# A change to a kernel

A Trainium2 kernel in raw Bass. Each change is traced through the code before it is run; then its result is given, and at the end why.

## The inputs

From the reference program:

~~~python
D_MODEL = 1024
BATCH = 1
SEQ = 512
DEPTH = 1
CHUNK = 64
EPS = 1e-6
NEG_INF = -1e30
SSD_EXPAND = 2
D_SSD = SSD_EXPAND * D_MODEL
SSD_HEAD_DIM = 64
SSD_HEADS = D_SSD // SSD_HEAD_DIM
SSD_GROUPS = 4
SSD_STATE = 128
CONV_K = 4
CONV_DIM = D_SSD + 2 * SSD_GROUPS * SSD_STATE
ATTN_HEAD_DIM = 64
ATTN_HEADS = D_MODEL // ATTN_HEAD_DIM
ATTN_KV_HEADS = 4
ROPE_DIM = ATTN_HEAD_DIM // 4
ROPE_THETA = 500000.0
IDX_HEADS = 8
IDX_DIM = 64
DSA_MAX_TOPK = 256
QBLOCK = 128
IN_SIZES = (D_SSD, CONV_DIM, SSD_HEADS,
            ATTN_HEADS * ATTN_HEAD_DIM, ATTN_KV_HEADS * ATTN_HEAD_DIM, ATTN_KV_HEADS * ATTN_HEAD_DIM,
            IDX_HEADS * IDX_DIM, IDX_DIM, IDX_HEADS,
            D_MODEL, D_MODEL)
IN_DIM = sum(IN_SIZES)
PEER_HEADS = 8
PEER_TOPK = 16
N_KEYS = 128
N_EXPERTS = N_KEYS * N_KEYS
PEER_DKEY = 128
PEER_BLOCK = 128
kernel_name = "hybrid_ssd_dsa_peer_adaln_block"
~~~

The reference program's inputs, by name, type and shape:

~~~text
x: float32 [1, 512, 1024]
c: float32 [1, 1024]
positions: int32 [1, 512]
w_ada: float32 [1, 1024, 6144]
b_ada: float32 [1, 6144]
g_norm1: float32 [1, 1024]
g_norm2: float32 [1, 1024]
w_in: float32 [1, 1024, 9320]
conv_w: float32 [1, 4, 3072]
conv_b: float32 [1, 3072]
dt_bias: float32 [1, 32]
a_log: float32 [1, 32]
d_skip: float32 [1, 32]
g_ssd: float32 [1, 2048]
q_norm_g: float32 [1, 64]
k_norm_g: float32 [1, 64]
w_ssd_br: float32 [1, 2048, 1024]
w_attn_br: float32 [1, 1024, 1024]
w_out: float32 [1, 1024, 1024]
w_peer_q: float32 [1, 1024, 1024]
peer_subkeys: float32 [1, 8, 2, 128, 64]
peer_u: float32 [1, 16384, 1024]
peer_v: float32 [1, 16384, 1024]
~~~

## The kernel

This version passes the check below. Parts that the changes do not touch are left out, as marked.

~~~python
from contextlib import ExitStack
import numpy as np
import concourse.bass as bass
from concourse import mybir
P = 128
T, D = 512, 1024
NT, NK = T // P, D // P
CHUNK = 64
EPS = 1e-6
NEG = -1e30
SSD_H, SSD_P, SSD_G, SSD_N = 32, 64, 4, 128
D_SSD = SSD_H * SSD_P
NY = D_SSD // P
NX = (D_SSD + 2 * SSD_G * SSD_N) // P
CONV_K = 4
AH, KVH, DH = 16, 4, 64
IH = 8
TOPK = 128
ROT = 8
ROPE_THETA = 500000.0
PH, PK, NKEYS = 8, 16, 128
C_Z, C_XBC, C_DT = 0, 2048, 5120
C_Q, C_K, C_QI, C_KI, C_G = 5152, 6176, 6688, 7200, 7272
NSMALL = SSD_H + 64 + IH
CW = 512
GT = 8
NG = NKEYS // GT
TC = 32
NTC = T // TC
TWO_PI = 2 * np.pi
# ... lines 31 to 33 left out
MAGIC = 12582912.0
PI_F = 3.1415925
class Steps:
    def __init__(self, eng, sem):
        self.eng, self.sem, self.n, self.off = eng, sem, 0, 0
    def __call__(self, ins):
        ins.then_inc(self.sem, 1)
        self.n += 1
        return ins
    def wait(self):
        self.eng.wait_ge(self.sem, self.n + self.off)
    def enter(self, i, per):
        self.start, self.per, self.off = self.n, per, i * per
    def leave(self, count):
        assert self.n - self.start == self.per, (self.n - self.start, self.per)
        self.n, self.off = self.start + self.per * count, 0
# ... lines 50 to 56 left out
        self.b1 = self.b0 + blocks
        self.p1 = self.p0 + blocks * (units - 1)
# ... lines 59 to 71 left out
def build(nc, A, stop=99):
    F, R, U32, I32 = mybir.dt.float32, mybir.dt.float32r, mybir.dt.uint32, mybir.dt.int32
    ALU, ACT, AX = mybir.AluOpType, mybir.ActivationFunctionType, mybir.AxisListType
    SMALL, QI, KV, Q, XBC, Z, GATES, BR_S, BR_A, OUT, PQ = sections()
    PU0 = PQ.u1
    BASE = 16512
    KB = 1024
    def at(name, shape, dt, kb):
        return nc.alloc_sbuf_tensor_at(name, shape, dt, offset=BASE + int(kb * KB))
    xT = at("xT", [P, NK, T], F, 0)
    hTh = at("hTh", [P, NK, T], R, 16)
    hTl = at("hTl", [P, NK, T], R, 32)
    raw = at("raw", [P, 4, 1024], F, 48)
    whi = at("whi", [P, 2, 1024], R, 64)
    wlo = at("wlo", [P, 2, 1024], R, 72)
# ... lines 87 to 96 left out
    iota = const("iota", [P, P])
# ... lines 98 to 121 left out
    R0 = 88
# ... lines 123 to 182 left out
    pqT = at("pqT", [P, PH, T], F, R0 + 32)
    skbd = at("skbd", [P, PH, 2, NKEYS], F, R0)
    sc = at("sc", [P, PH, 2, NKEYS], F, R0 + 8)
    cand = at("cand", [P, PH, PK, PK], F, R0 + 16)
    eqa = at("eqa", [P, PH, PK, PK], F, R0 + 24)
    v8 = at("v8", [P, PH, 2, PK], F, R0 + 48)
    i8 = at("i8", [P, PH, 2, PK], U32, R0 + 49)
    if8 = at("if8", [P, PH, 2, PK], F, R0 + 50)
    sv = at("sv", [P, PH, PK], F, R0 + 51)
    ci = at("ci", [P, PH, PK], U32, R0 + 51.5)
    cab = at("cab", [P, 2, PH, PK], U32, R0 + 52)
    cabf = at("cabf", [P, 2, PH, PK], F, R0 + 53)
    sel = at("sel", [P, 3, PH * PK], F, R0 + 54)
    gsm = at("gsm", [P, 2, PH], F, R0 + 55.5)
    selT = at("selT", [P, 3, T], F, R0 + 56)
    oh1 = at("oh1", [P, 8, P], F, R0 + 62)
    oh2 = at("oh2", [P, 8, P], F, R0 + 66)
    gst = at("gst", [P, 2, NKEYS, TC], F, R0 + 76)
    acc = at("acc", [P, NK, T], F, R0)
    ach = at("ach", [P, GT, T], R, R0 + 16)
    acl = at("acl", [P, GT, T], R, R0 + 32)
    gel = at("gel", [P, 2, T], F, R0 + 48)
    gac = at("gac", [P, 2, T], F, R0 + 52)
    gg = at("gg", [P, NTC, GT, TC], F, R0 + 60)
    z_d = nc.dram_tensor("z_scratch", (NT, P, D_SSD), F, kind="Internal").ap()
    g_d = nc.dram_tensor("gates_scratch", (16, P, T), F, kind="Internal").ap()
    acs_d = nc.dram_tensor("acs_scratch", (SSD_H, T), F, kind="Internal").ap()
    w_d = nc.dram_tensor("expert_gates_scratch", (NTC, P, NKEYS * TC), F, kind="Internal").ap()
    ctx = ExitStack()
    with ctx:
        bank = [ctx.enter_context(nc.psum_tensor(f"bank{i}", [P, 512], F)) for i in range(8)]
        def sem(name):
            return ctx.enter_context(nc.semaphore(name))
        raw_full = [sem(f"raw_full{i}") for i in range(4)]
# ... lines 217 to 219 left out
        hi_done, lo_done, unit_used = sem("hi_done"), sem("lo_done"), sem("unit_used")
        acc_done, acc_free = sem("acc_done"), sem("acc_free")
# ... lines 222 to 249 left out
        x1_done, sk_in, sc_done = sem("x1_done"), sem("sk_in"), sem("sc_done")
        sc_full, pk_done, sub_done = sem("sc_full"), sem("pk_done"), sem("sub_done")
        gexp_done, sel_ready, selT_tp = sem("gexp_done"), sem("sel_ready"), sem("selT_tp")
        selT_done, oh_made, w_done = sem("selT_done"), sem("oh_made"), sem("w_done")
        w_evac, up_done, gelu_done = sem("w_evac"), sem("up_done"), sem("gelu_done")
        gated, act_hi, act_ready = sem("gated"), sem("act_hi"), sem("act_ready")
        down_done, added, gg_in = sem("down_done"), sem("added"), sem("gg_in")
        out_made, out_done = sem("out_made"), sem("out_done")
        gate_in = [sem(f"gate_in{k}") for k in range(2)]
        w_out = [sem(f"w_out{k}") for k in range(2)]
        block = ctx.enter_context(nc.Block())
        def last_unit_waits(eng, s, b, j):
            if j == 1:
                if not (isinstance(b, int) and s.b0 + b == 0):
                    eng.wait_ge(acc_done, 4 * s.b0 + b * 4)
            else:
                n = s.p0 + b * (s.units - 1) + max(j - 1, 0)
                if not (isinstance(n, int) and n == 0):
                    eng.wait_ge(unit_used, n)
        def src_n(src):
            return int(np.prod(src.shape[1:]))
        def first_units(sp):
            sp.dma_start(raw[:, 0, 0:2 * NSMALL].rearrange("p (a c) -> p a c", a=2),
                         A["w_small"][0:256, :].rearrange("(a p) c -> p a c", a=2)).then_inc(raw_full[0], 16)
        def expert_free(eng, g, n):
            if n in (0, 1):
                if isinstance(g, int) and g == 0:
                    if n == 0:
                        eng.wait_ge(unit_used, PQ.p1)
                    else:
                        eng.wait_ge(acc_done, 4 * PQ.b1)
                else:
                    eng.wait_ge(down_done, g * GT + (n - 1))
            elif n < GT + 2:
                eng.wait_ge(up_done, g * GT + (n - 1))
            else:
                eng.wait_ge(down_done, g * GT + (n - GT - 1))
        BR_S_free0 = BR_S.b0 - Z.blocks - GATES.blocks
        h_pair = (hTh, hTl)
        def out_t(pe, i):
            pe.wait_ge(o_ready, 2 * i + 2)
            for b in range(2):
                if i:
                    pe.wait_ge(attn_ready, 2 * i)
                for f in range(4):
                    ins = pe.transpose(bank[1 + b][:, f * P:(f + 1) * P], otok[:, (4 * b + f) * P:(4 * b + f + 1) * P], ident[:])
                ins.then_inc(ot_done, 1)
        def picks_t(pe, i):
            pe.wait_ge(sel_ready, i + 1)
            if i:
                pe.wait_ge(selT_done, i)
            for e in range(3):
                ins = pe.transpose(bank[4][:, e * P:(e + 1) * P], sel[:, e], ident[:])
            ins.then_inc(selT_tp, 1)
        @block.sync
        def _(sp):
# ... lines 306 to 325 left out
            def load(src, s, b, j):
                u = s.u0 + j + b * s.units
                if not (isinstance(u, int) and u < 4):
                    sp.wait_ge(lo_done, u - 3)
                sp.dma_start(raw[:, j % 4, 0:src_n(src)]
                             .rearrange("p (a c) -> p a c", a=2), src).then_inc(raw_full[j % 4], 16)
            def unit_src(w, c0, n, j):
                return w[256 * j:256 * j + 256, c0:c0 + n].rearrange("(a p) c -> p a c", a=2)
# ... lines 334 to 353 left out
            with sp.Fori(0, NG) as g:
                for n, src in enumerate((A["U"], A["V"])):
                    for j in range(GT):
                        sp.wait_ge(lo_done, PU0 + 2 * GT * g + GT * n + j - 3)
                        sp.dma_start(raw[:, j % 4, :],
                                     src[bass.ds(g * GT + j, 1)].rearrange("o p n -> p (o n)")).then_inc(raw_full[j % 4], 16)
            for m in range(NK):
                sp.wait_ge(out_made, m + 1)
                sp.dma_start(A["out"][m * P:(m + 1) * P, :], xT[:, m, :]).then_inc(out_done, 16)
            sp.wait_ge(out_done, 16 * NK)
        @block.gpsimd
        def _(pool):
# ... lines 366 to 431 left out
            for half in range(2):
                pool.dma_start(skbd[64 * half:64 * half + 64, :, half, :],
                               skv[64 * half:64 * half + 64]).then_inc(sk_in, 16)
            with pool.Fori(0, NTC // 2) as c:
                for k in range(2):
                    pool.wait_ge(w_evac, 16 * c + 8 * k + 8)
                    pool.dma_start(w_d[bass.ds(c * 2 + k, 1)].rearrange("o p n -> p (o n)"),
                                   gst[:, k].rearrange("p e t -> p (e t)")).then_inc(w_out[k], 16)
            for k in range(2):
                pool.wait_ge(w_out[k], 16 * NTC // 2)
            wv = w_d.rearrange("c p (g n) -> p c g n", n=GT * TC)
            pool.dma_start(gg[:].rearrange("p c e t -> p c (e t)"), wv[:, :, 0, :]).then_inc(gg_in, 16)
            with pool.Fori(1, NG) as g:
                pool.wait_ge(gated, GT * g)
                pool.dma_start(gg[:].rearrange("p c e t -> p c (e t)"),
                               wv[:, :, bass.ds(g, 1), :].rearrange("p c o n -> p c (o n)")).then_inc(gg_in, 16)
            pool.wait_ge(gg_in, 16 * NG)
        @block.scalar
        def _(act):
# ... lines 451 to 665 left out
            for i in range(NT):
                for q in range(4):
                    act.wait_ge(sc_done, 4 * i + q + 1)
                    if i:
                        act.wait_ge(pk_done, i)
                    act.activation(sc[:, 2 * q:2 * q + 2].rearrange("p h a n -> p (h a n)"), bank[q][:],
                                   ACT.Copy).then_inc(sc_full, 1)
                act.wait_ge(sub_done, i + 1)
                act.activation(sv[:], sv[:], ACT.Exp).then_inc(gexp_done, 1)
                act.wait_ge(selT_tp, i + 1)
                act.activation(selT[:, :, i * P:(i + 1) * P],
                               bank[4][:, 0:3 * P].rearrange("p (a t) -> p a t", a=3), ACT.Copy).then_inc(selT_done, 1)
            def gate_evac(c, first):
                for k in range(2):
                    if not first:
                        act.wait_ge(w_out[k], c * 16)
                    for q in range(8):
                        n = 8 * k + q
                        act.wait_ge(w_done, c * 16 + (n + 1))
                        act.activation(gst[:, k, :, 4 * q:4 * q + 4].rearrange("p e t -> p t e"),
                                       bank[5 + n % 2][:].rearrange("p (t e) -> p t e", t=4),
                                       ACT.Copy).then_inc(w_evac, 1)
            gate_evac(0, True)
            with act.Fori(1, NTC // 2) as c:
                gate_evac(c, False)
            def expert_hi(g, n):
                act.wait_ge(raw_full[n % 4], 16 * (PU0 // 4 + n // 4 + 1) + g * 64)
                expert_free(act, g, n)
                act.activation(whi[:, n % 2], raw[:, n % 4], ACT.Copy).then_inc(hi_done, 1)
            def group(g, is_last):
                for n in range(2 * GT):
                    if n < 2 * GT - 1:
                        expert_hi(g, n + 1)
                    elif not is_last:
                        expert_hi(g + 1, 0)
                    if n < GT:
                        act.wait_ge(up_done, g * GT + (n + 1))
                        gd = g * GT + (n - 1)
                        if not (isinstance(gd, int) and gd <= 0):
                            act.wait_ge(gated, gd)
                        act.activation(gel[:, n % 2], bank[n % 2][:], ACT.Gelu).then_inc(gelu_done, 1)
                        act.wait_ge(gated, g * GT + (n + 1))
                        if not (isinstance(g, int) and g == 0):
                            act.wait_ge(down_done, g * GT)
                        act.activation(ach[:, n], gac[:, n % 2], ACT.Copy).then_inc(act_hi, 1)
            group(0, False)
            with act.Fori(1, NG - 1) as g:
                group(g, False)
            group(NG - 1, True)
        @block.vector
        def _(dve):
            step = Steps(dve, dve_step)
            def do(ins):
                step(ins)
                step.wait()
            def lo(s, b, j):
                dve.wait_ge(hi_done, s.u0 + j + 1 + b * s.units)
                n = 2 * NSMALL if s is SMALL else 1024
                dve.tensor_tensor(wlo[:, j % 2, 0:n], raw[:, j % 4, 0:n], whi[:, j % 2, 0:n].bitcast(F),
                                  ALU.subtract).then_inc(lo_done, 1)
# ... lines 726 to 962 left out
            def bc(x, n=SSD_P):
                return x.unsqueeze(2).to_broadcast([P, x.shape[1], n])
# ... lines 965 to 1090 left out
            dve.wait_ge(hi_done, PU0 + 1)
            dve.tensor_tensor(wlo[:, 0], raw[:, 0], whi[:, 0].bitcast(F), ALU.subtract).then_inc(lo_done, 1)
            for i in range(NT):
                dve.wait_ge(sc_full, 4 * i + 4)
                for h in range(PH):
                    for e in range(2):
                        row = sc[:, h, e]
# ... lines 1098 to 1104 left out
                dve.sem_inc(pk_done, 1)
# ... lines 1106 to 1139 left out
                dve.tensor_tensor(sel[:, 2].rearrange("p (h k) -> p h k", k=PK), sv[:],
                                  gsm[:, 1].unsqueeze(2).to_broadcast([P, PH, PK]), ALU.mult).then_inc(sel_ready, 1)
                dve.wait_ge(sel_ready, i + 1)
            dve.wait_ge(selT_done, NT)
            def onehots(c, first):
                sT = selT[:].rearrange("p a t -> p (a t)")
                for n in range(2 * TC):
                    r = n % 8
                    if n % 4 == 0 and not (first and n < 8):
                        dve.wait_ge(w_done, c * 16 + (n // 4 - 1))
                    t = c * 64 + n
                    step(dve.tensor_scalar(oh1[:, r], iota[:], sT[:, bass.ds(t, 1)],
                                           sT[:, bass.ds(t + 2 * T, 1)], ALU.is_equal, ALU.mult))
                    ins = dve.tensor_scalar(oh2[:, r], iota[:], sT[:, bass.ds(t + T, 1)], None, ALU.is_equal)
                    if n % 4 == 3:
                        ins.then_inc(oh_made, 1)
                    else:
                        step(ins)
# ... lines 1158 to 1160 left out
            step.n += (NTC // 2 - 2) * (2 * TC + 3 * TC // 2)
            do(dve.memset(acc[:], 0.0))
            def expert_lo(g, n):
                dve.wait_ge(hi_done, PU0 + n + 1 + g * (2 * GT))
                dve.tensor_tensor(wlo[:, n % 2], raw[:, n % 4], whi[:, n % 2].bitcast(F), ALU.subtract).then_inc(lo_done, 1)
            def group(g, is_last):
                for n in range(2 * GT):
                    if n < 2 * GT - 1:
                        expert_lo(g, n + 1)
                    elif not is_last:
                        expert_lo(g + 1, 0)
                    if n < GT:
                        if n == 0:
                            dve.wait_ge(gg_in, 16 + g * 16)
                        dve.wait_ge(gelu_done, g * GT + (n + 1))
                        if not (isinstance(g, int) and g == 0 and n < 2):
                            dve.wait_ge(act_ready, g * GT + (n - 1))
                        dve.tensor_tensor(gac[:, n % 2].rearrange("p (c t) -> p c t", t=TC),
                                          gel[:, n % 2].rearrange("p (c t) -> p c t", t=TC),
                                          gg[:, :, n, :], ALU.mult).then_inc(gated, 1)
                        dve.wait_ge(act_hi, g * GT + (n + 1))
                        dve.tensor_tensor(acl[:, n], gac[:, n % 2], ach[:, n].bitcast(F), ALU.subtract).then_inc(act_ready, 1)
                    else:
                        m = n - GT
                        dve.wait_ge(down_done, g * GT + (m + 1))
                        if not (isinstance(g, int) and g == 0):
                            dve.wait_ge(added, g * GT + (m - GT + 1))
                        dve.tensor_tensor(acc[:, m], acc[:, m], bank[2 + m % 2][:], ALU.add).then_inc(added, 1)
            group(0, False)
            with dve.Fori(1, NG - 1) as g:
                group(g, False)
            group(NG - 1, True)
            for m in range(NK):
                dve.wait_ge(added, GT * (NG - 1) + m + 1)
                dve.scalar_tensor_tensor(xT[:, m], acc[:, m], mod[:, 40 + m:41 + m], xT[:, m], ALU.mult,
                                         ALU.add).then_inc(out_made, 1)
        @block.tensor
        def _(pe):
# ... lines 1199 to 1401 left out
            pe.wait_ge(sk_in, 32)
            pe.wait_ge(acc_free, 4 * (PQ.b1 - 8))
            for i in range(NT):
                for q in range(4):
                    if i:
                        pe.wait_ge(sc_full, 4 * (i - 1) + q + 1)
                    for h in range(2):
                        hh = 2 * q + h
                        ins = pe.matmul(bank[q][:, 256 * h:256 * h + 256], pqT[:, hh, i * P:(i + 1) * P],
                                        skbd[:, hh].rearrange("p a n -> p (a n)"), start=True, stop=True)
                    ins.then_inc(sc_done, 1)
                if i:
                    picks_t(pe, i - 1)
            picks_t(pe, NT - 1)
            def gate_tiles(c, first):
                for n in range(16):
                    pe.wait_ge(oh_made, c * 16 + (n + 1))
                    if not (first and n < 2):
                        pe.wait_ge(w_evac, c * 16 + (n - 1))
                    for q in range(4):
                        r = (4 * n + q) % 8
                        ins = pe.matmul(bank[5 + n % 2][:, q * P:(q + 1) * P], oh2[:, r], oh1[:, r], start=True, stop=True)
                    ins.then_inc(w_done, 1)
            gate_tiles(0, True)
            with pe.Fori(1, NTC // 2) as c:
                gate_tiles(c, False)
            def group(g, first):
                for n in range(2 * GT):
                    pe.wait_ge(lo_done, PU0 + n + 1 + g * (2 * GT))
                    up = n < GT
                    o = bank[n % 2] if up else bank[2 + n % 2]
                    if up and not (first and n < 2):
                        pe.wait_ge(gelu_done, g * GT + (n - 1))
                    if not up and not (first and n < GT + 2):
                        pe.wait_ge(added, g * GT + (n - GT - 1))
                    for k in range(NK):
                        if n == GT:
                            pe.wait_ge(act_ready, g * GT + (k + 1))
                        wh, wl = whi[:, n % 2, k * P:(k + 1) * P], wlo[:, n % 2, k * P:(k + 1) * P]
                        xh, xl = (hTh[:, k], hTl[:, k]) if up else (ach[:, k], acl[:, k])
                        for q, (x, y) in enumerate(((wh, xh), (wh, xl), (wl, xh))):
                            ins = pe.matmul(o[:], x, y, start=(k == 0 and q == 0), stop=(k == NK - 1 and q == 2))
                    ins.then_inc(up_done if up else down_done, 1)
            group(0, True)
            with pe.Fori(1, NG) as g:
                group(g, False)
IN_NAMES = ("xT", "cT", "pos", "w_ada", "b_ada", "g1", "g2", "w_in", "w_small", "conv_w", "conv_b", "dt_bias",
# ... lines 1449 to 1467 left out
def kernel(**inputs):
# ... lines 1469 to 1472 left out
    aps = {n: nc.dram_tensor(n, arrays[n].shape, mybir.dt.from_np(arrays[n].dtype), kind="ExternalInput").ap()
           for n in IN_NAMES}
    aps["out"] = nc.dram_tensor("out", (D, T), mybir.dt.float32, kind="ExternalOutput").ap()
# ... lines 1476 to 1479 left out
~~~

## The check

Each version is built for the chip and then run in the instruction-level simulator with its race detector on. The run must end, and the outputs must be finite and agree with the reference within bounds. A version can fail by a data race, a semaphore race, a deadlock, NaN or inf, wrong values, a read of memory that it has not written, or a refusal by the build. The simulator fills memory that was never written with NaN and refuses most reads of bytes that still belong to an earlier tile.

## Change 1, to the kernel above

~~~diff
--- before.py
+++ after.py
@@ -27,6 +27,12 @@
 NG = NKEYS // GT
 TC = 32
 NTC = T // TC
+NUP = NKEYS
+ROUTE = 16
+GATE0 = NT * ROUTE
+GATE1 = GATE0 + 4
+TAIL0 = GATE1 + T // 16
+TAIL1 = TAIL0 + 16
 TWO_PI = 2 * np.pi
 C1 = 6.28125
 C2 = float(np.float32(int((TWO_PI - C1) * 2 ** 21) / 2 ** 21))
@@ -181,32 +187,34 @@
     hf2 = at("hf2", [P, NK, T], F, R0 + 16)
     rms2 = at("rms2", [P, 2, T], F, R0 + 64)
     pqT = at("pqT", [P, PH, T], F, R0 + 32)
-    skbd = at("skbd", [P, PH, 2, NKEYS], F, R0)
-    sc = at("sc", [P, PH, 2, NKEYS], F, R0 + 8)
-    cand = at("cand", [P, PH, PK, PK], F, R0 + 16)
-    eqa = at("eqa", [P, PH, PK, PK], F, R0 + 24)
-    v8 = at("v8", [P, PH, 2, PK], F, R0 + 48)
-    i8 = at("i8", [P, PH, 2, PK], U32, R0 + 49)
-    if8 = at("if8", [P, PH, 2, PK], F, R0 + 50)
-    sv = at("sv", [P, PH, PK], F, R0 + 51)
-    ci = at("ci", [P, PH, PK], U32, R0 + 51.5)
-    cab = at("cab", [P, 2, PH, PK], U32, R0 + 52)
-    cabf = at("cabf", [P, 2, PH, PK], F, R0 + 53)
-    sel = at("sel", [P, 3, PH * PK], F, R0 + 54)
-    gsm = at("gsm", [P, 2, PH], F, R0 + 55.5)
-    selT = at("selT", [P, 3, T], F, R0 + 56)
-    oh1 = at("oh1", [P, 8, P], F, R0 + 62)
-    oh2 = at("oh2", [P, 8, P], F, R0 + 66)
-    gst = at("gst", [P, 2, NKEYS, TC], F, R0 + 76)
+    sc = at("sc", [P, NT, PH, 2, NKEYS], F, R0)
+    skbd = at("skbd", [P, PH, 2, NKEYS], F, R0 + 48)
+    cand = at("cand", [P, PH, PK, PK], F, R0 + 56)
+    eqa = at("eqa", [P, PH, PK, PK], F, R0 + 64)
+    v8 = at("v8", [P, PH, 2, PK], F, R0 + 72)
+    i8 = at("i8", [P, PH, 2, PK], U32, R0 + 73)
+    if8 = at("if8", [P, PH, 2, PK], F, R0 + 74)
+    sv = at("sv", [P, PH, PK], F, R0 + 75)
+    ci = at("ci", [P, PH, PK], U32, R0 + 75.5)
+    cab = at("cab", [P, 2, PH, PK], U32, R0 + 76)
+    cabf = at("cabf", [P, 2, PH, PK], F, R0 + 77)
+    sel = at("sel", [P, 3, PH * PK], F, R0 + 78)
+    gsm = at("gsm", [P, 2, PH], F, R0 + 79.5)
+    oh1 = at("oh1", [P, 8, 2, P], R, R0 + 80)
+    oh2 = at("oh2", [P, 8, P], R, R0 + 88)
+    selT = at("selT", [P, 3, T], F, R0 + 92)
+    ghl = at("ghl", [P, 2, T], R, R0 + 98)
+    gst = at("gst", [P, 2, NKEYS, TC], F, R0 + 32)
     acc = at("acc", [P, NK, T], F, R0)
-    ach = at("ach", [P, GT, T], R, R0 + 16)
-    acl = at("acl", [P, GT, T], R, R0 + 32)
-    gel = at("gel", [P, 2, T], F, R0 + 48)
-    gac = at("gac", [P, 2, T], F, R0 + 52)
-    gg = at("gg", [P, NTC, GT, TC], F, R0 + 60)
+    ach = at("ach", [P, 2, GT, T], R, R0 + 16)
+    acl = at("acl", [P, 2, GT, T], R, R0 + 48)
+    ain = at("ain", [P, GT, T], F, R0 + 80)
+    gg = at("gg", [P, NTC, GT, TC], F, R0 + 96)
+    gel = at("gel", [P, 2, T], F, R0 + 112)
     z_d = nc.dram_tensor("z_scratch", (NT, P, D_SSD), F, kind="Internal").ap()
     g_d = nc.dram_tensor("gates_scratch", (16, P, T), F, kind="Internal").ap()
     acs_d = nc.dram_tensor("acs_scratch", (SSD_H, T), F, kind="Internal").ap()
+    a_d = nc.dram_tensor("activations_scratch", (NUP, P, T), F, kind="Internal").ap()
     w_d = nc.dram_tensor("expert_gates_scratch", (NTC, P, NKEYS * TC), F, kind="Internal").ap()
     ctx = ExitStack()
     with ctx:
@@ -248,15 +256,18 @@
         a_split_hi, a_split, gate_used = sem("a_split_hi"), sem("a_split"), sem("gate_used")
         mg_done, m_hi, m_split = sem("mg_done"), sem("m_hi"), sem("m_split")
         x1_done, sk_in, sc_done = sem("x1_done"), sem("sk_in"), sem("sc_done")
-        sc_full, pk_done, sub_done = sem("sc_full"), sem("pk_done"), sem("sub_done")
+        sc_full, sub_done = sem("sc_full"), sem("sub_done")
         gexp_done, sel_ready, selT_tp = sem("gexp_done"), sem("sel_ready"), sem("selT_tp")
         selT_done, oh_made, w_done = sem("selT_done"), sem("oh_made"), sem("w_done")
         w_evac, up_done, gelu_done = sem("w_evac"), sem("up_done"), sem("gelu_done")
         gated, act_hi, act_ready = sem("gated"), sem("act_hi"), sem("act_ready")
         down_done, added, gg_in = sem("down_done"), sem("added"), sem("gg_in")
+        up_split = sem("up_split")
+        ain_in, ghl_hi = sem("ain_in"), sem("ghl_hi")
         out_made, out_done = sem("out_made"), sem("out_done")
         gate_in = [sem(f"gate_in{k}") for k in range(2)]
         w_out = [sem(f"w_out{k}") for k in range(2)]
+        spilled = [sem(f"spilled{k}") for k in range(2)]
         block = ctx.enter_context(nc.Block())
         def last_unit_waits(eng, s, b, j):
             if j == 1:
@@ -271,19 +282,23 @@
         def first_units(sp):
             sp.dma_start(raw[:, 0, 0:2 * NSMALL].rearrange("p (a c) -> p a c", a=2),
                          A["w_small"][0:256, :].rearrange("(a p) c -> p a c", a=2)).then_inc(raw_full[0], 16)
-        def expert_free(eng, g, n):
-            if n in (0, 1):
-                if isinstance(g, int) and g == 0:
-                    if n == 0:
-                        eng.wait_ge(unit_used, PQ.p1)
-                    else:
-                        eng.wait_ge(acc_done, 4 * PQ.b1)
+        def expert_free(eng, n, r=0):
+            if isinstance(r, int) and n + r < 2:
+                if n + r == 0:
+                    eng.wait_ge(unit_used, PQ.p1)
                 else:
-                    eng.wait_ge(down_done, g * GT + (n - 1))
-            elif n < GT + 2:
-                eng.wait_ge(up_done, g * GT + (n - 1))
+                    eng.wait_ge(acc_done, 4 * PQ.b1)
             else:
-                eng.wait_ge(down_done, g * GT + (n - GT - 1))
+                eng.wait_ge(up_done, r + (n - 1))
+        def down_free(eng, n, r=0):
+            if isinstance(r, int) and n + r < 2:
+                eng.wait_ge(up_done, NUP - 1 + n + r)
+            else:
+                eng.wait_ge(down_done, r + (n - 1))
+        def picks_evac(i):
+            nc.scalar.wait_ge(selT_tp, i + 1)
+            nc.scalar.activation(selT[:, :, i * P:(i + 1) * P],
+                                 bank[4][:, 0:3 * P].rearrange("p (a t) -> p a t", a=3), ACT.Copy).then_inc(selT_done, 1)
         BR_S_free0 = BR_S.b0 - Z.blocks - GATES.blocks
         h_pair = (hTh, hTl)
         def out_t(pe, i):
@@ -351,12 +366,16 @@
                         load(cols[j][:, :, bass.ds(b, 1), :].rearrange("p a o c -> p a (o c)"), s, b, j)
             if stop <= 4:
                 return
-            with sp.Fori(0, NG) as g:
-                for n, src in enumerate((A["U"], A["V"])):
-                    for j in range(GT):
-                        sp.wait_ge(lo_done, PU0 + 2 * GT * g + GT * n + j - 3)
-                        sp.dma_start(raw[:, j % 4, :],
-                                     src[bass.ds(g * GT + j, 1)].rearrange("o p n -> p (o n)")).then_inc(raw_full[j % 4], 16)
+            for src, split, n0, last, n1 in ((A["U"], up_split, 0, lo_done, PU0), (A["V"], lo_done, PU0, up_split, NUP)):
+                four = src.rearrange("(c j) p n -> j c p n", j=4)
+                for j in range(4):
+                    sp.wait_ge(last, n1 + j - 3)
+                    sp.dma_start(raw[:, j, :], four[j][0]).then_inc(raw_full[j], 16)
+                with sp.Fori(1, NUP // 4) as c:
+                    for j in range(4):
+                        sp.wait_ge(split, c * 4 + (n0 + j - 3))
+                        sp.dma_start(raw[:, j, :], four[j][bass.ds(c, 1)].rearrange("o p n -> p (o n)")
+                                     ).then_inc(raw_full[j], 16)
             for m in range(NK):
                 sp.wait_ge(out_made, m + 1)
                 sp.dma_start(A["out"][m * P:(m + 1) * P, :], xT[:, m, :]).then_inc(out_done, 16)
@@ -432,20 +451,33 @@
             for half in range(2):
                 pool.dma_start(skbd[64 * half:64 * half + 64, :, half, :],
                                skv[64 * half:64 * half + 64]).then_inc(sk_in, 16)
-            with pool.Fori(0, NTC // 2) as c:
-                for k in range(2):
-                    pool.wait_ge(w_evac, 16 * c + 8 * k + 8)
-                    pool.dma_start(w_d[bass.ds(c * 2 + k, 1)].rearrange("o p n -> p (o n)"),
-                                   gst[:, k].rearrange("p e t -> p (e t)")).then_inc(w_out[k], 16)
+            pool.wait_ge(sk_in, 32)
+            def up_lo(n, r=0):
+                pool.wait_ge(hi_done, r + (PU0 + n + 1))
+                pool.tensor_tensor(wlo[:, n % 2], raw[:, n % 4], whi[:, n % 2].bitcast(F), ALU.subtract).then_inc(up_split, 1)
+            wv = w_d.rearrange("c p (g n) -> p c g n", n=GT * TC)
+            av = a_d.rearrange("(g e) p t -> g p e t", e=GT)
+            def load_group(g):
+                pool.dma_start(ain[:], av[bass.ds(g, 1)].rearrange("o p e t -> p (o e) t")).then_inc(ain_in, 16)
+                pool.dma_start(gg[:].rearrange("p c e t -> p c (e t)"),
+                               wv[:, :, bass.ds(g, 1), :].rearrange("p c o n -> p c (o n)")).then_inc(gg_in, 16)
+            with pool.Fori(0, TAIL0 + 8, 4) as r:
+                for j in range(4):
+                    up_lo(j, r)
             for k in range(2):
                 pool.wait_ge(w_out[k], 16 * NTC // 2)
-            wv = w_d.rearrange("c p (g n) -> p c g n", n=GT * TC)
-            pool.dma_start(gg[:].rearrange("p c e t -> p c (e t)"), wv[:, :, 0, :]).then_inc(gg_in, 16)
+                pool.wait_ge(spilled[k], 16 * GT // 2)
+            load_group(0)
+            with pool.Fori(TAIL0 + 8, NUP, 4) as r:
+                for j in range(4):
+                    up_lo(j, r)
+            for k in range(2):
+                pool.wait_ge(spilled[k], 16 * NUP // 2)
             with pool.Fori(1, NG) as g:
-                pool.wait_ge(gated, GT * g)
-                pool.dma_start(gg[:].rearrange("p c e t -> p c (e t)"),
-                               wv[:, :, bass.ds(g, 1), :].rearrange("p c o n -> p c (o n)")).then_inc(gg_in, 16)
+                pool.wait_ge(act_ready, g * GT)
+                load_group(g)
             pool.wait_ge(gg_in, 16 * NG)
+            pool.wait_ge(ain_in, 16 * NG)
         @block.scalar
         def _(act):
             step = Steps(act, act_step)
@@ -663,55 +695,97 @@
                     act.activation(pqT[:, 4 * b + t], bank[t][:], ACT.Copy).then_inc(acc_free, 1)
             if stop <= 4:
                 return
+            for n in range(4 * NT):
+                act.wait_ge(sc_done, n + 1)
+                act.activation(sc[:, n // 4, 2 * (n % 4):2 * (n % 4) + 2].rearrange("p h a n -> p (h a n)"),
+                               bank[2 + n % 2][:], ACT.Copy).then_inc(sc_full, 1)
+            av = a_d.rearrange("(c j) p t -> j c p t", j=4)
+            def up_hi(n, r=0):
+                act.wait_ge(raw_full[n % 4], 16 * (PU0 // 4 + n // 4 + 1) + r * 4)
+                expert_free(act, n, r)
+                act.activation(whi[:, n % 2], raw[:, n % 4], ACT.Copy).then_inc(hi_done, 1)
+            def down_hi(n, r=0):
+                act.wait_ge(raw_full[n % 4], 16 * ((PU0 + NUP) // 4 + n // 4 + 1) + r * 4)
+                down_free(act, n, r)
+                act.activation(whi[:, n % 2], raw[:, n % 4], ACT.Copy).then_inc(hi_done, 1)
+            def up_unit(n, c=0, is_last=False, first=False):
+                r = c * 4
+                if is_last:
+                    down_hi(0)
+                else:
+                    up_hi(n + 1, r)
+                act.wait_ge(up_done, r + (n + 1))
+                if not first:
+                    act.wait_ge(spilled[n % 2], 16 * (n // 2) + r * 8)
+                act.activation(gel[:, n % 2], bank[n % 2][:], ACT.Gelu).then_inc(gelu_done, 1)
+                act.wait_ge(gelu_done, r + (n + 1))
+                act.dma_start(av[n % 4][bass.ds(c + n // 4, 1)].rearrange("o p t -> p (o t)"), gel[:, n % 2]).then_inc(spilled[n % 2], 16)
+            def act_part(g, t, par):
+                act.wait_ge(gated, g * GT + (t + 1))
+                act.activation(ach[:, par, t], ain[:, t], ACT.Copy).then_inc(act_hi, 1)
             for i in range(NT):
-                for q in range(4):
-                    act.wait_ge(sc_done, 4 * i + q + 1)
-                    if i:
-                        act.wait_ge(pk_done, i)
-                    act.activation(sc[:, 2 * q:2 * q + 2].rearrange("p h a n -> p (h a n)"), bank[q][:],
-                                   ACT.Copy).then_inc(sc_full, 1)
+                if i == 0:
+                    for n in range(4):
+                        up_unit(n, first=n < 2)
+                with act.Fori(ROUTE // 4 * i + (1 if i == 0 else 0), ROUTE // 4 * (i + 1)) as c:
+                    for n in range(4):
+                        up_unit(n, c)
                 act.wait_ge(sub_done, i + 1)
                 act.activation(sv[:], sv[:], ACT.Exp).then_inc(gexp_done, 1)
-                act.wait_ge(selT_tp, i + 1)
-                act.activation(selT[:, :, i * P:(i + 1) * P],
-                               bank[4][:, 0:3 * P].rearrange("p (a t) -> p a t", a=3), ACT.Copy).then_inc(selT_done, 1)
-            def gate_evac(c, first):
-                for k in range(2):
-                    if not first:
-                        act.wait_ge(w_out[k], c * 16)
-                    for q in range(8):
-                        n = 8 * k + q
-                        act.wait_ge(w_done, c * 16 + (n + 1))
-                        act.activation(gst[:, k, :, 4 * q:4 * q + 4].rearrange("p e t -> p t e"),
-                                       bank[5 + n % 2][:].rearrange("p (t e) -> p t e", t=4),
-                                       ACT.Copy).then_inc(w_evac, 1)
-            gate_evac(0, True)
-            with act.Fori(1, NTC // 2) as c:
-                gate_evac(c, False)
-            def expert_hi(g, n):
-                act.wait_ge(raw_full[n % 4], 16 * (PU0 // 4 + n // 4 + 1) + g * 64)
-                expert_free(act, g, n)
-                act.activation(whi[:, n % 2], raw[:, n % 4], ACT.Copy).then_inc(hi_done, 1)
-            def group(g, is_last):
-                for n in range(2 * GT):
-                    if n < 2 * GT - 1:
-                        expert_hi(g, n + 1)
-                    elif not is_last:
-                        expert_hi(g + 1, 0)
-                    if n < GT:
-                        act.wait_ge(up_done, g * GT + (n + 1))
-                        gd = g * GT + (n - 1)
-                        if not (isinstance(gd, int) and gd <= 0):
-                            act.wait_ge(gated, gd)
-                        act.activation(gel[:, n % 2], bank[n % 2][:], ACT.Gelu).then_inc(gelu_done, 1)
-                        act.wait_ge(gated, g * GT + (n + 1))
-                        if not (isinstance(g, int) and g == 0):
+                if i:
+                    picks_evac(i - 1)
+            for n in range(4):
+                up_unit(GATE0 + n)
+            picks_evac(NT - 1)
+            act.wait_ge(selT_done, NT)
+            act.activation(ghl[:, 0], selT[:, 2], ACT.Copy).then_inc(ghl_hi, 1)
+            def gate_evac(c, n, first):
+                k = n // 2
+                if n % 2 == 0 and not first:
+                    act.wait_ge(w_out[k], c * 16)
+                for q in range(4):
+                    act.wait_ge(w_done, c * 16 + (4 * n + q + 1))
+                    c0 = 16 * (n % 2) + 4 * q
+                    act.activation(gst[:, k, :, c0:c0 + 4].rearrange("p e t -> p t e"),
+                                   bank[5 + q % 2][:].rearrange("p (t e) -> p t e", t=4), ACT.Copy).then_inc(w_evac, 1)
+                if n % 2 == 1:
+                    act.wait_ge(w_evac, c * 16 + (4 * n + 4))
+                    act.dma_start(wpair[bass.ds(c, 1), k].rearrange("o p n -> p (o n)"),
+                                  gst[:, k].rearrange("p e t -> p (e t)")).then_inc(w_out[k], 16)
+            wpair = w_d.rearrange("(c k) p n -> c k p n", k=2)
+            for n in range(4):
+                up_unit(GATE1 + n)
+                gate_evac(0, n, True)
+            with act.Fori(1, (TAIL0 - GATE1) // 4) as c:
+                for n in range(4):
+                    up_unit(n, c + GATE1 // 4)
+                    gate_evac(c, n, False)
+            with act.Fori(TAIL0 // 4, TAIL1 // 4) as c:
+                for n in range(4):
+                    up_unit(n, c)
+            for t in range(GT):
+                act_part(0, t, 0)
+            with act.Fori(TAIL1 // 4, NUP // 4 - 1) as c:
+                for n in range(4):
+                    up_unit(n, c)
+            for n in range(4):
+                up_unit(NUP - 4 + n, 0, is_last=n == 3)
+            def down_group(g, par, first, is_last):
+                for m in range(GT):
+                    if not (is_last and m == GT - 1):
+                        down_hi(par * GT + m + 1, (g - par) * GT)
+                    if m >= 4 and not is_last:
+                        if m == 4 and not first:
                             act.wait_ge(down_done, g * GT)
-                        act.activation(ach[:, n], gac[:, n % 2], ACT.Copy).then_inc(act_hi, 1)
-            group(0, False)
-            with act.Fori(1, NG - 1) as g:
-                group(g, False)
-            group(NG - 1, True)
+                        for t in (2 * (m - 4), 2 * (m - 4) + 1):
+                            act_part(g + 1, t, 1 - par)
+            down_group(0, 0, True, False)
+            down_group(1, 1, False, False)
+            with act.Fori(2, NG - 2, 2) as g:
+                down_group(g, 0, False, False)
+                down_group(g + 1, 1, False, False)
+            down_group(NG - 2, 0, False, False)
+            down_group(NG - 1, 1, False, True)
         @block.vector
         def _(dve):
             step = Steps(dve, dve_step)
@@ -1088,13 +1162,11 @@
                     lo(PQ, 1, 0)
             if stop <= 4:
                 return
-            dve.wait_ge(hi_done, PU0 + 1)
-            dve.tensor_tensor(wlo[:, 0], raw[:, 0], whi[:, 0].bitcast(F), ALU.subtract).then_inc(lo_done, 1)
             for i in range(NT):
                 dve.wait_ge(sc_full, 4 * i + 4)
                 for h in range(PH):
                     for e in range(2):
-                        row = sc[:, h, e]
+                        row = sc[:, i, h, e]
                         do(dve.max(v8[:, h, e, 0:8], row))
                         step(dve.max_index(i8[:, h, e, 0:8], v8[:, h, e, 0:8], row))
                         step.wait()
@@ -1102,7 +1174,6 @@
                         do(dve.max(v8[:, h, e, 8:16], row))
                         step(dve.max_index(i8[:, h, e, 8:16], v8[:, h, e, 8:16], row))
                 step.wait()
-                dve.sem_inc(pk_done, 1)
                 step(dve.tensor_copy(if8[:], i8[:]))
                 for h in range(PH):
                     step(dve.tensor_tensor(cand[:, h], v8[:, h, 0].unsqueeze(2).to_broadcast([P, PK, PK]),
@@ -1140,17 +1211,20 @@
                 dve.tensor_tensor(sel[:, 2].rearrange("p (h k) -> p h k", k=PK), sv[:],
                                   gsm[:, 1].unsqueeze(2).to_broadcast([P, PH, PK]), ALU.mult).then_inc(sel_ready, 1)
                 dve.wait_ge(sel_ready, i + 1)
-            dve.wait_ge(selT_done, NT)
+            dve.wait_ge(ghl_hi, 1)
+            do(dve.tensor_tensor(ghl[:, 1], selT[:, 2], ghl[:, 0].bitcast(F), ALU.subtract))
             def onehots(c, first):
                 sT = selT[:].rearrange("p a t -> p (a t)")
+                gT = ghl[:].rearrange("p a t -> p (a t)").bitcast(F)
                 for n in range(2 * TC):
-                    r = n % 8
+                    q = n % 8
                     if n % 4 == 0 and not (first and n < 8):
                         dve.wait_ge(w_done, c * 16 + (n // 4 - 1))
                     t = c * 64 + n
-                    step(dve.tensor_scalar(oh1[:, r], iota[:], sT[:, bass.ds(t, 1)],
-                                           sT[:, bass.ds(t + 2 * T, 1)], ALU.is_equal, ALU.mult))
-                    ins = dve.tensor_scalar(oh2[:, r], iota[:], sT[:, bass.ds(t + T, 1)], None, ALU.is_equal)
+                    for e in range(2):
+                        step(dve.tensor_scalar(oh1[:, q, e], iota[:], sT[:, bass.ds(t, 1)],
+                                               gT[:, bass.ds(t + e * T, 1)], ALU.is_equal, ALU.mult))
+                    ins = dve.tensor_scalar(oh2[:, q], iota[:], sT[:, bass.ds(t + T, 1)], None, ALU.is_equal)
                     if n % 4 == 3:
                         ins.then_inc(oh_made, 1)
                     else:
@@ -1158,38 +1232,48 @@
             onehots(0, True)
             with dve.Fori(1, NTC // 2) as c:
                 onehots(c, False)
-            step.n += (NTC // 2 - 2) * (2 * TC + 3 * TC // 2)
+            step.n += (NTC // 2 - 2) * (2 * 2 * TC + 3 * TC // 2)
+            dve.wait_ge(w_done, T // 4)
             do(dve.memset(acc[:], 0.0))
-            def expert_lo(g, n):
-                dve.wait_ge(hi_done, PU0 + n + 1 + g * (2 * GT))
+            def gate_tiles(g, ts, par):
+                for t in ts:
+                    dve.tensor_tensor(ain[:, t].rearrange("p (c t) -> p c t", t=TC),
+                                      ain[:, t].rearrange("p (c t) -> p c t", t=TC), gg[:, :, t, :],
+                                      ALU.mult).then_inc(gated, 1)
+                for t in ts:
+                    dve.wait_ge(act_hi, g * GT + (t + 1))
+                    dve.tensor_tensor(acl[:, par, t], ain[:, t], ach[:, par, t].bitcast(F), ALU.subtract).then_inc(act_ready, 1)
+            for t in range(0, GT, 2):
+                if t == 0:
+                    dve.wait_ge(ain_in, 16)
+                    dve.wait_ge(gg_in, 16)
+                gate_tiles(0, (t, t + 1), 0)
+            def down_lo(n, r=0):
+                dve.wait_ge(hi_done, r + (PU0 + NUP + n + 1))
                 dve.tensor_tensor(wlo[:, n % 2], raw[:, n % 4], whi[:, n % 2].bitcast(F), ALU.subtract).then_inc(lo_done, 1)
-            def group(g, is_last):
-                for n in range(2 * GT):
-                    if n < 2 * GT - 1:
-                        expert_lo(g, n + 1)
-                    elif not is_last:
-                        expert_lo(g + 1, 0)
-                    if n < GT:
-                        if n == 0:
-                            dve.wait_ge(gg_in, 16 + g * 16)
-                        dve.wait_ge(gelu_done, g * GT + (n + 1))
-                        if not (isinstance(g, int) and g == 0 and n < 2):
-                            dve.wait_ge(act_ready, g * GT + (n - 1))
-                        dve.tensor_tensor(gac[:, n % 2].rearrange("p (c t) -> p c t", t=TC),
-                                          gel[:, n % 2].rearrange("p (c t) -> p c t", t=TC),
-                                          gg[:, :, n, :], ALU.mult).then_inc(gated, 1)
-                        dve.wait_ge(act_hi, g * GT + (n + 1))
-                        dve.tensor_tensor(acl[:, n], gac[:, n % 2], ach[:, n].bitcast(F), ALU.subtract).then_inc(act_ready, 1)
-                    else:
-                        m = n - GT
-                        dve.wait_ge(down_done, g * GT + (m + 1))
-                        if not (isinstance(g, int) and g == 0):
-                            dve.wait_ge(added, g * GT + (m - GT + 1))
-                        dve.tensor_tensor(acc[:, m], acc[:, m], bank[2 + m % 2][:], ALU.add).then_inc(added, 1)
-            group(0, False)
-            with dve.Fori(1, NG - 1) as g:
-                group(g, False)
-            group(NG - 1, True)
+            def down_group(g, par, first, is_last):
+                for m in range(GT):
+                    if not (is_last and m == GT - 1):
+                        down_lo(par * GT + m + 1, (g - par) * GT)
+                    if m >= 4 and not is_last:
+                        if m == 4:
+                            dve.wait_ge(ain_in, 16 * (2) + g * 16)
+                            dve.wait_ge(gg_in, 16 * (2) + g * 16)
+                            if not first:
+                                dve.wait_ge(down_done, g * GT)
+                        gate_tiles(g + 1, (2 * (m - 4), 2 * (m - 4) + 1), 1 - par)
+                    dve.wait_ge(down_done, g * GT + (m + 1))
+                    if not first:
+                        dve.wait_ge(added, g * GT + (m - GT + 1))
+                    dve.tensor_tensor(acc[:, m], acc[:, m], bank[2 + m % 2][:], ALU.add).then_inc(added, 1)
+            down_lo(0)
+            down_group(0, 0, True, False)
+            down_group(1, 1, False, False)
+            with dve.Fori(2, NG - 2, 2) as g:
+                down_group(g, 0, False, False)
+                down_group(g + 1, 1, False, False)
+            down_group(NG - 2, 0, False, False)
+            down_group(NG - 1, 1, False, True)
             for m in range(NK):
                 dve.wait_ge(added, GT * (NG - 1) + m + 1)
                 dve.scalar_tensor_tensor(xT[:, m], acc[:, m], mod[:, 40 + m:41 + m], xT[:, m], ALU.mult,
@@ -1401,50 +1485,76 @@
                 return
             pe.wait_ge(sk_in, 32)
             pe.wait_ge(acc_free, 4 * (PQ.b1 - 8))
+            for n in range(4 * NT):
+                i = n // 4
+                if n >= 2:
+                    pe.wait_ge(sc_full, n - 1)
+                for h in range(2):
+                    hh = 2 * (n % 4) + h
+                    ins = pe.matmul(bank[2 + n % 2][:, 256 * h:256 * h + 256], pqT[:, hh, i * P:(i + 1) * P],
+                                    skbd[:, hh].rearrange("p a n -> p (a n)"), start=True, stop=True)
+                ins.then_inc(sc_done, 1)
+            def three_pass(o, slot, xh, xl, wait=None):
+                for k in range(NK):
+                    if wait:
+                        wait(k)
+                    wh, wl = whi[:, slot, k * P:(k + 1) * P], wlo[:, slot, k * P:(k + 1) * P]
+                    for q, (x, y) in enumerate(((wh, xh(k)), (wh, xl(k)), (wl, xh(k)))):
+                        ins = pe.matmul(o[:], x, y, start=(k == 0 and q == 0), stop=(k == NK - 1 and q == 2))
+                return ins
+            def up_unit(n, r=0, first=False):
+                pe.wait_ge(up_split, r + (n + 1))
+                if not first:
+                    pe.wait_ge(gelu_done, r + (n - 1))
+                three_pass(bank[n % 2], n % 2, lambda k: hTh[:, k], lambda k: hTl[:, k]).then_inc(up_done, 1)
+            def gate_banks(c, n, first):
+                for q in range(4):
+                    pe.wait_ge(oh_made, c * 16 + (4 * n + q + 1))
+                    if not (first and n == 0 and q < 2):
+                        pe.wait_ge(w_evac, c * 16 + (4 * n + q - 1))
+                    for k in range(4):
+                        s = (4 * q + k) % 8
+                        for e in range(2):
+                            ins = pe.matmul(bank[5 + q % 2][:, k * P:(k + 1) * P], oh2[:, s], oh1[:, s, e],
+                                            start=(e == 0), stop=(e == 1))
+                    ins.then_inc(w_done, 1)
             for i in range(NT):
-                for q in range(4):
-                    if i:
-                        pe.wait_ge(sc_full, 4 * (i - 1) + q + 1)
-                    for h in range(2):
-                        hh = 2 * q + h
-                        ins = pe.matmul(bank[q][:, 256 * h:256 * h + 256], pqT[:, hh, i * P:(i + 1) * P],
-                                        skbd[:, hh].rearrange("p a n -> p (a n)"), start=True, stop=True)
-                    ins.then_inc(sc_done, 1)
+                if i == 0:
+                    for n in range(4):
+                        up_unit(n, first=n < 2)
+                with pe.Fori(ROUTE * i + (4 if i == 0 else 0), ROUTE * (i + 1), 4) as r:
+                    for n in range(4):
+                        up_unit(n, r)
                 if i:
                     picks_t(pe, i - 1)
+            for n in range(4):
+                up_unit(GATE0 + n)
             picks_t(pe, NT - 1)
-            def gate_tiles(c, first):
-                for n in range(16):
-                    pe.wait_ge(oh_made, c * 16 + (n + 1))
-                    if not (first and n < 2):
-                        pe.wait_ge(w_evac, c * 16 + (n - 1))
-                    for q in range(4):
-                        r = (4 * n + q) % 8
-                        ins = pe.matmul(bank[5 + n % 2][:, q * P:(q + 1) * P], oh2[:, r], oh1[:, r], start=True, stop=True)
-                    ins.then_inc(w_done, 1)
-            gate_tiles(0, True)
-            with pe.Fori(1, NTC // 2) as c:
-                gate_tiles(c, False)
-            def group(g, first):
-                for n in range(2 * GT):
-                    pe.wait_ge(lo_done, PU0 + n + 1 + g * (2 * GT))
-                    up = n < GT
-                    o = bank[n % 2] if up else bank[2 + n % 2]
-                    if up and not (first and n < 2):
-                        pe.wait_ge(gelu_done, g * GT + (n - 1))
-                    if not up and not (first and n < GT + 2):
-                        pe.wait_ge(added, g * GT + (n - GT - 1))
-                    for k in range(NK):
-                        if n == GT:
-                            pe.wait_ge(act_ready, g * GT + (k + 1))
-                        wh, wl = whi[:, n % 2, k * P:(k + 1) * P], wlo[:, n % 2, k * P:(k + 1) * P]
-                        xh, xl = (hTh[:, k], hTl[:, k]) if up else (ach[:, k], acl[:, k])
-                        for q, (x, y) in enumerate(((wh, xh), (wh, xl), (wl, xh))):
-                            ins = pe.matmul(o[:], x, y, start=(k == 0 and q == 0), stop=(k == NK - 1 and q == 2))
-                    ins.then_inc(up_done if up else down_done, 1)
-            group(0, True)
-            with pe.Fori(1, NG) as g:
-                group(g, False)
+            for n in range(4):
+                up_unit(GATE1 + n)
+                gate_banks(0, n, True)
+            with pe.Fori(1, (TAIL0 - GATE1) // 4) as c:
+                for n in range(4):
+                    up_unit(n, c * 4 + GATE1)
+                    gate_banks(c, n, False)
+            with pe.Fori(TAIL0, NUP, 4) as r:
+                for n in range(4):
+                    up_unit(n, r)
+            def down_group(g, par, first):
+                for m in range(GT):
+                    pe.wait_ge(lo_done, g * GT + (PU0 + m + 1))
+                    if first and m < 2:
+                        pe.wait_ge(sc_full, 4 * NT)
+                    else:
+                        pe.wait_ge(added, g * GT + (m - 1))
+                    three_pass(bank[2 + m % 2], m % 2, lambda k: ach[:, par, k], lambda k: acl[:, par, k],
+                               (lambda k: pe.wait_ge(act_ready, g * GT + (k + 1))) if m == 0 else None
+                               ).then_inc(down_done, 1)
+            down_group(0, 0, True)
+            down_group(1, 1, False)
+            with pe.Fori(2, NG, 2) as g:
+                down_group(g, 0, False)
+                down_group(g + 1, 1, False)
 IN_NAMES = ("xT", "cT", "pos", "w_ada", "b_ada", "g1", "g2", "w_in", "w_small", "conv_w", "conv_b", "dt_bias",
             "a_log", "d_skip", "g_ssd", "q_g", "k_g", "w_ssd_br", "w_attn_br", "w_out", "w_peer_q", "subkeys", "U", "V")
 def lay_out(inp):
~~~

### Trace

1. Hunks in diff order.
   - Constants: NUP=128, ROUTE=16, GATE0=64, GATE1=68, TAIL0=100, TAIL1=116.
   - SBUF map: expert and routing buffers are moved or resized; `ghl`, `ain`, DRAM `a_d` are new; `gac` is gone.
   - Semaphores: `pk_done` removed; `up_split`, `ain_in`, `ghl_hi`, `spilled[2]` added. `expert_free` is rewritten; `down_free`, `picks_evac` are new.
   - sync: all U units, then all V units, through `raw`.
   - gpsimd: `wlo` for U, group loads.
   - scalar: scores, up units with spill, gates on banks 5/6, down groups.
   - vector: routing on `sc[:, i]`, split one-hots, gating, down sums.
   - tensor: scores on banks 2/3, up on 0/1, gates on 5/6, down on 2/3.

2. Space, in KiB from R0. `sc` 0–32, `skbd` 48–56, `cand` 56–64, `eqa` 64–72, small tiles 72–79.6, `oh1` 8·2·128·4 = 8 KiB at 80–88, `oh2` 88–92, `selT` 92–98, `ghl` 98–102. `gst` 32–64. Later `acc` 0–16, `ach` 16–48, `acl` 48–80, `ain` 80–96, `gg` 96–112, `gel` 112–116. The end is 16512 + 204·1024 = 225408 bytes, below the 229376 bytes of a trn2 partition in the Trainium skill's SBUF page. It fits.

3. Does sync overwrite a live `raw` slot? U slot j first waits `lo_done >= PU0+j-3`, the last PQ unit of that slot. Then c=1, j=0 waits `up_split >= 1`, unit 0 split; c=31, j=3 waits 124, unit 123. V starts at `up_split >= 125+j`, unit 124+j. V at c=1, j=0 waits `lo_done >= PU0+1`, which fits because `lo_done` no longer counts U. Closed.

4. Up weights. `up_hi(n+1, r)` waits `up_done >= r+n`. Unit 2 waits 1, unit 68 waits 67: the unit two back is multiplied. `raw_full` for unit 4 (n=4, r=0) is 16·(PU0/4+2), its second U load; for n=4, r=96 it is 16·(PU0/4+26), unit 100. Gpsimd waits `hi_done >= PU0+N+1`, so `wlo[N%2]` is free through scalar's wait. Its operands are SBUF, legal there. Unit 0's hi is made in an unseen line; the removed vector block waited on the same `PU0+1`, and the two integer zeros keep their meaning if an old call to `expert_free` remains.

5. Banks 0/1 and `gel`. Tensor unit N waits `gelu_done >= N-1`. Scalar waits `spilled[N%2] >= 16*(N//2)`: N=2 gives 16, N=68 gives 544, N=127 gives 1008, each all earlier spills of that parity. The Trainium skill's DMA page warns about two DMAs in flight on one semaphore; here the previous one of a parity is waited in full before the next Gelu, so only one is in flight. The spill itself follows `gelu_done >= N+1`. Closed.

6. Scores. Tensor n waits `sc_full >= n-1` from n=2, alternating banks 2 and 3; scalar writes `sc[:, n//4]`. Could `sc`, which vector edits in place, be overwritten without `pk_done`? Each i now has its own 8 KiB. `sc` overlaps `hf2` at 16–32, but those values became the operands of PQ products that precede `sc_done`. The zero halves of `skbd` and the guard at its new place 48–56 lie in unseen lines; nothing is concluded from them.

7. Routing order. Scalar at i runs 16 units, waits `sub_done`, does Exp, then evacuates picks i-1. Tensor runs the same 16 units, then `picks_t(i-1)`. For i=1 it needs `sel_ready >= 1`, with no need for scalar's Exp of i=1. `picks_t(2)` needs `selT_done >= 2`, made in iteration 2. Picks 3 follow unit 67 on both. A vector wait on `selT_tp >= i` would be met; the line guarding `sel` is unseen. No printed cycle.

8. Gates. `ghl[:, 0]` follows `selT_done >= 4`; vector makes the low half after `ghl_hi` and waits for it. A c has 64 tokens and 16 `oh_made`; matmul slot `(4*q+k)%8` equals the token modulo 8. Bank index M=4n+q waits `w_evac >= 16c+M-1`, the bank's last use. Each 128-column region opens with e=0 and closes with e=1 before the next opens, so clearing the bank's bits harms no open group. Step count: 128+48 = 176 per trip, matching `2*2*TC + 3*TC//2`, times 6 untraced trips. `gst` column `16*(n%2)+4q` covers 0–31; slot k waits `w_out[k] >= 16c`; its DMA waits `w_evac >= 16c+4n+4`. `gst` over `pqT`, `skbd`, `cand`: vector finished `cand` before `oh_made`, tensor finished scores before the gates.

9. Does `load_group(0)` clobber one-hots or `selT`? It needs both `w_out` at 128, all eight stores per slot, hence every gate matmul and one-hot, plus `spilled` at 64 each, activations 0–7. Does this stall gpsimd fatally? It has split units 0–107; the last gate pair needs unit 99. Scalar then reaches 115 while gpsimd issues the loads and splits 108 on. Scalar's `act_part(0, ...)` waits for vector, which waits for these loads and then, pair by pair, for scalar's `act_hi`. No deadlock.

10. Group buffers. `ach`/`acl` parity 0 lie over `sc` and `gst`; the first write follows `ain_in`, hence `w_out`. Load g waits `act_ready >= 8g`, so `ain` and `gg` of g-1 are fully read; for g≥1 all spills (1024 each) are also in. Vector's group g+1 waits `ain_in >= 16(g+2)`: 32 at g=0, 256 at g=14. Parity reuse waits `down_done >= 8g` on both engines. The in-place product is read by scalar after `gated`, and by vector after `act_hi`.

11. Down. `down_hi(0)` waits `up_done >= 127`, `down_hi(1)` 128, later `down_done >= N-1`. `down_group(1, 1, ...)` starts at index 9 with r=0; g+1 in the loop gives r=8g. `lo_done` is PU0+N+1. Tensor waits `added >= N-1`; the first two wait `sc_full >= 16`. Loops 2..12 by 2, then 14 and 15, cover 16 groups. At m=4 scalar splits unit 5 after `down_done >= 4`, then gates; vector gates the same pair before waiting `down_done` 5. They advance together. `acc` is cleared after `w_done >= 128` and waited.

12. The unseen lines leave some risk around the earlier tenants of moved tiles and the guard of `sel`. No printed line yields a fault. The riskiest new access is the load of `ain`/`gg` over `oh1`, `selT` and `ghl`, closed by `pool.wait_ge(w_out[k], 16 * NTC // 2)`. The forecast is a pass.

Verdict before the run: it passes the check (chance of passing: 80 in 100).

### Result

The version passed the check.

## Why change 1 passed

A near version failed with a data race:

~~~text
RaceCondition: Single-core race (core 0)
READ(selT_159) without proper synchronization with prior op WRITE(selT_159) which is Activation instruction #742, but this READ is only synchronized with Activation instructions through #740.
Prior Instruction I-2594 : ACT Activation wait:S[selT_tp]>=4 out=[dt.float32@selT_159_set+384:[[1536, 128], [512, 3], [1, 128]]] in=[dt.float32@bank4_set:[[512, 128], [1, 384]], 0, 1, 0] func=ActivationFunctionType.Copy  update:S[selT_done]++1
Current Instruction I-2595 : ACT Activation out=[dt.float32r@ghl_160_set:[[1024, 128], [1, 512]]] in=[dt.float32@selT_159_set+1024:[[1536, 128], [1, 512]], 0, 1, 0] func=ActivationFunctionType.Copy  update:S[ghl_hi]++1
~~~

From that version to this one:

~~~diff
--- before.py
+++ after.py
@@ -738,4 +738,5 @@
                 up_unit(GATE0 + n)
             picks_evac(NT - 1)
+            act.wait_ge(selT_done, NT)
             act.activation(ghl[:, 0], selT[:, 2], ACT.Copy).then_inc(ghl_hi, 1)
             def gate_evac(c, n, first):
~~~

The easiest place to break is the new same-engine hand-over on the Scalar queue. `picks_evac(NT - 1)` writes columns 384 to 511 of all three planes of `selT`. The next activation fills `ghl[:, 0]` from `selT[:, 2]`, elements 1024 to 1535, so the two share elements 1408 to 1535. Between them stands `act.wait_ge(selT_done, NT)`. Each evacuation adds one to `selT_done`, so a value of 4 means all four have completed.

The near version lacks only that line. Its message names this pair: the write by I-2594 (Activation #742, `selT_tp>=4`, updating `selT_done`) and the read by I-2595 into `ghl`, synchronized only through #740.

The deciding rule is that off TensorE queue order does not stand for completed writes, even on one engine. The message applies it. The Trainium skill's VectorE page reports stale same-engine reads without a semaphore, among them a ScalarE accumulator output used as the next `scale`. This exact activation pair was not run on a chip.

In the kernel before the change only Vector read `selT`, behind `dve.wait_ge(selT_done, NT)`. The change adds a Scalar reader. Vector now waits for `ghl_hi`, which comes after that reader and so after the same count.

The trace in hindsight. The forecast was right. Step 8 decided it: "`ghl[:, 0]` follows `selT_done >= 4`" names the wait whose removal gives the race. It did not say that writer and reader are neighbours on one engine, and step 12 ranked the load over `oh1`, `selT` and `ghl` as riskier. The guard of `sel` in step 7, the PQ operands, the in-place edit of `sc` and the zero halves of `skbd` in step 6, and unit 0's first split in step 4 rest on left-out lines. The pass settles those doubts for the simulator only.

To carry over. When a change adds a reader of a buffer on the engine that also writes it, check that before the read this engine has a wait that covers the last writer's completion, such as one on its completion semaphore or on a later signal from an engine that waited for it, or an explicit drain; a wait on another engine alone does not cover this reader.
